# A change to a kernel

A Trainium2 kernel in Tile. Each change is traced through the code before it is run; then its result is given, and at the end why.

## The inputs

From the reference program:

~~~python
D_MODEL = 1024
BATCH = 1
SEQ = 512
DEPTH = 1
CHUNK = 64
HEAD_DIM = 64
H_SB = 8
H_CH = 8
W_SB = H_SB * HEAD_DIM
W_CH = H_CH * HEAD_DIM
MIX_WIDTH = W_SB + W_CH
LOOKBACK = 8
BAND = (LOOKBACK + 1) * CHUNK
REL_CLIP = 128
Q_BLOCK = 128
D_FF = 2816
PLE_DIM = 256
EPS = 1e-6
NEG_INF = -1e30
kernel_name = "hybrid_stickbreak_chunkattn_macaron_block"
_drawn_inputs = setup_inputs
def setup_inputs(seed: int = 0) -> dict:
    key = jax.random.key(seed)
    ks = jax.random.split(key, 24)
    f32 = jnp.float32
    def w(k, shape, fan_in):
        return jax.random.normal(k, shape, f32) * (fan_in ** -0.5)
    def gain(k, n):
        return 1.0 + 0.05 * jax.random.normal(k, (DEPTH, n), f32)
    return {
        "x": jax.random.normal(ks[0], (BATCH, SEQ, D_MODEL), f32),
        "p": jax.random.normal(ks[1], (DEPTH, BATCH, SEQ, PLE_DIM), f32),
        "g_ffn1_pre": gain(ks[2], D_MODEL),
        "g_ffn1_post": gain(ks[3], D_MODEL),
        "w_ffn1_gate": w(ks[4], (DEPTH, D_MODEL, D_FF), D_MODEL),
        "w_ffn1_up": w(ks[5], (DEPTH, D_MODEL, D_FF), D_MODEL),
        "w_ffn1_down": w(ks[6], (DEPTH, D_FF, D_MODEL), D_FF),
        "g_mix_pre": gain(ks[7], D_MODEL),
        "g_mix_post": gain(ks[8], D_MODEL),
        "w_in": w(ks[9], (DEPTH, D_MODEL, 3 * MIX_WIDTH), D_MODEL),
        "g_out_sb": gain(ks[10], W_SB),
        "g_out_ch": gain(ks[11], W_CH),
        "rel_bias": 0.02 * jax.random.normal(ks[12], (DEPTH, H_CH, 2 * REL_CLIP + 1), f32),
        "w_out": w(ks[13], (DEPTH, MIX_WIDTH, D_MODEL), MIX_WIDTH),
        "g_ffn2_pre": gain(ks[14], D_MODEL),
        "g_ffn2_post": gain(ks[15], D_MODEL),
        "w_ffn2_gate": w(ks[16], (DEPTH, D_MODEL, D_FF), D_MODEL),
        "w_ffn2_up": w(ks[17], (DEPTH, D_MODEL, D_FF), D_MODEL),
        "w_ffn2_down": w(ks[18], (DEPTH, D_FF, D_MODEL), D_FF),
        "w_ple_proj": w(ks[19], (DEPTH, PLE_DIM, D_MODEL), PLE_DIM),
        "w_ple_gate": w(ks[20], (DEPTH, D_MODEL, D_MODEL), D_MODEL),
        "g_ple_post": gain(ks[21], D_MODEL),
    }
def setup_inputs(seed=0):
    import zlib
    import numpy as np
    out = dict(_drawn_inputs(seed))
    spreads = {}
    factors = {'rel_bias': 8.0, 'g_ffn2_pre': 2.837, 'g_ffn2_post': 4.064, 'g_ple_post': 2.999}
    for name, (base, spread) in spreads.items():
        noise = np.random.default_rng([zlib.crc32(name.encode()), seed]).standard_normal(out[name].shape)
        drawn = base * np.exp(spread * noise) if base else spread * noise
        out[name] = __import__('jax').numpy.asarray(drawn.astype(out[name].dtype))
    for name, factor in factors.items():
        out[name] = (out[name] * factor).astype(out[name].dtype)
    return out
~~~

## The kernel

This version passes the check below. Parts that the changes do not touch are left out, as marked.

~~~python
from contextlib import ExitStack, contextmanager
import numpy as np
import concourse.bass as bass
import concourse.tile as tile
from concourse import mybir
from concourse._compat import with_exitstack
F32 = mybir.dt.float32
F32R = mybir.dt.float32r
I32 = mybir.dt.int32
AF = mybir.ActivationFunctionType
ALU = mybir.AluOpType
PSUM = bass.MemoryType.PSUM
P = 128
T = 512
HT = 256
D = 1024
KD = 8
DFF = 2816
KF = 22
EPS = 1e-6
LOOK = 3
RAW = 2
LAG_T = 3
LAG_AV = 5
START = 15
FILL = (2, 4, 3, 4, 3, 3, 2, 2, 4, 3, 2, 2, 3, 3, 2, 3, 4, 3, 2, 0, 4, 3, 2, 2, 2, 3, 4, 3, 4, 3, 3, 2, 3, 2, 1, 3, 3, 4, 4, 3, 2, 4, 2, 3, 3, 2, 4, 2, 3, 3, 1, 1, 1, 4, 3, 1, 3, 0, 0, 1, 0, 1, 1, 0, 1, 0, 0, 0, 0)
G_F1PRE, G_F1POST, G_MPRE, G_MPOST, G_F2PRE, G_F2POST, G_SB, G_CH = 0, 8, 16, 24, 32, 40, 48, 52
HALVES = ((0, HT), (HT, T))
PLAIN = 4
PAIRS = (KF - PLAIN) // 2
GROUPS = ((0, PLAIN), (4, 10), (10, 16), (16, KF))
BUILD = 3
GAPS = (("U0", 0), ("U2", 0), ("U4", 0), ("U3", 0), ("U6", 0), ("U5", 0), ("s0", 2), ("s2", 0), ("U1", 0))
ORDER = (0, 1, 2, 4, 3, 6, 5)
LAST = 6
N1, Q1A, Q1B, NMA, NMB = (1, 25, 35), (13, 20), (8, 21), (34, 51), (68, 81)
QMA, QMB, N2A, N2B, Q2A, Q2B = (7, 13), (14, 21), (45, 73), (74, 77), (14, 21), (9, 14)
NO0, NO1 = (1, 6, 2), (5, 4)
DUP = True
ACT_SCALE = (0, 1)
B_AT, B_FIRST, NEXT_AT = 5, 0, (5, 7, 7, 7)
WARM = 9
TAIL_ROOT = 3
PLAN = (("v", 0, 0), ("v", 0, 1), ("qk", 2), ("qk", 3), ("v", 1, 0), ("qk", 4), ("qk", 5), ("qk", 6), ("v", 1, 1), ("qk", 7))
@with_exitstack
def block_kernel(ctx, tc, xT, pT, gains, ident_d, bias_d, wgu1, wst1, wd1, wdst1, wqk, wv, wo, wgu2, wst2, wd2, wdst2, wpp, wpg, gple, out):
    nc = tc.nc
    pe, act, dve, pool = nc.tensor, nc.scalar, nc.vector, nc.gpsimd
    cp = ctx.enter_context(tc.tile_pool(name="const", bufs=1))
    wp = ctx.enter_context(tc.tile_pool(name="wp", bufs=4))
    up = ctx.enter_context(tc.tile_pool(name="up", bufs=1))
    up.tile([P, 48], F32, name="place", tag="place", bufs=1)
    tp = ctx.enter_context(tc.tile_pool(name="tp", bufs=4))
    pp = ctx.enter_context(tc.tile_pool(name="pp", bufs=2, space=PSUM))
    ctx.enter_context(tc.manual_schedule(engines={mybir.EngineType.PE}))
    h = cp.tile([P, KD, T], F32, name="h")
    ident = cp.tile([P, P], F32, name="ident")
    ones = cp.tile([P, P], F32, name="ones")
    gt = cp.tile([P, 64], F32, name="gt")
    acc = cp.tile([P, T], F32, name="acc")
    Rpre = cp.tile([P, T], F32, name="Rpre")
    eps = cp.tile([P, 1], F32, name="eps")
    Rc, rq = cp.tile([P, 4], F32, name="Rc"), cp.tile([P, 8], F32, name="rq")
    Rq, nRq = rq[:, 0:4], rq[:, 4:8]
    def psum(tag, name, cols=T):
        return pp.tile([P, cols], F32, name=name, tag=tag, bufs=2)
    def tmp(name, tag):
        return tp.tile([P, T], F32, name=name, tag=f"t{tag}", bufs=1)
    def small(name):
        return tp.tile([P, 4], F32, name=name, tag=name.rstrip("01"), bufs=1)
    def gcol(base, k):
        return gt[:, base + k:base + k + 1]
    chunks = []
    def ffn_order():
        items = []
        for p in range(PAIRS):
            items.append((p,))
            for g in range(1, len(GROUPS) - 1):
                if p == (GROUPS[g][1] - PLAIN) // 2:
                    items += [(g, q) for q in range(2)]
        places = {7 * n + 2 * i: ("p", op, item) for n, item in enumerate(items) for i, op in enumerate(ORDER)}
        plain = [("d", 0, m) for m in range(KD)]
        for place, d in zip((-2, -1, 1, 3, 5), plain[3:]):
            places[place] = d
        for n, step in zip((9, 11, 13), (("e", len(GROUPS) - 1, 0), ("e", len(GROUPS) - 1, 1), ("more", 0, 0))):
            places[7 * len(items) - 7 + n] = step
        return [("e", 0, m) for m in range(3)] + [places[i] for i in sorted(places)]
    ffn_steps = ffn_order()
    def ffn_chunks(w_gu, w_st, w_d, w_dst, first=0):
        chunks.extend((w_gu[c], 1024) for c in range(first, 4 + 2 * PLAIN - 4))
        for kind, a, b in ffn_steps:
            if kind == "more":
                continue
            if kind != "p":
                chunks.append((w_d[a, b], (GROUPS[a][1] - GROUPS[a][0]) * P))
            elif len(b) == 1:
                chunks.append((w_st[b[0]], (a, b, 1024)))
            else:
                chunks.append((w_dst[b[0] - 1, b[1]], (a, b, 768)))
        chunks.extend((w_d[len(GROUPS) - 1, m], (GROUPS[-1][1] - GROUPS[-1][0]) * P) for m in range(KD - LAST, KD))
    ffn_chunks(wgu1, wst1, wd1, wdst1)
    mixer_at = len(chunks)
    qk_chunks = [(wqk[g, i, j], 1024) for g in range(2) for i in range(4) for j in range(2)]
    v_chunks = [(wv[g, i, c], 1024) for g in range(2) for i in range(2) for c in range(2)]
    chunks.extend(qk_chunks[:4])
    for kind, *at in PLAN:
        if kind == "qk":
            chunks.extend(qk_chunks[2 * at[0]:2 * at[0] + 2])
        else:
            chunks.extend(v_chunks[4 * at[0] + 2 * at[1]:4 * at[0] + 2 * at[1] + 2])
    out_chunks = [(wo[g, c], 1024) for g in range(2) for c in range(4)]
    lead_chunks = [(wgu2[c], 1024) for c in range(4)]
    chunks.extend(out_chunks[:4 + B_FIRST] + lead_chunks + out_chunks[4 + B_FIRST:])
    lead_at = len(chunks) - 8 + B_FIRST
    ffn_chunks(wgu2, wst2, wd2, wdst2, 4)
    deep = set(range(mixer_at, lead_at + 8 - B_FIRST))
    ple_at = len(chunks)
    chunks.append((pT, 1024))
    chunks.extend((wpp[c], 1024) for c in range(2))
    chunks.extend((wpg[c], 1024) for c in range(8))
    deep.update(range(ple_at, len(chunks)))
    raws, splits, marks = {}, {}, {}
    tp.tile([P, 8], F32, name="pad", tag="pad", bufs=1)
    pos, n_dma, n_split = [0], [0], [0]
    SUMS = {0: ("x", (0, 0), (1, 0)), 1: ("r", (0, 1), None), 2: ("x", None, (1, 1)), 3: ("x", None, (0, 1)),
            4: ("y", (1, 1), (1, 0)), 5: ("x", None, None), 6: ("y", None, None)}
    running = {}
    def emit_dma(cuts=1, queues=(nc.sync,)):
        i = n_dma[0]
        src, n = chunks[i]
        n_dma[0] += 1
        if isinstance(n, tuple):
            op, item, n = n
            kind, block, _ = SUMS[op]
            if block is None:
                return
            r = wp.tile([P, 1024], F32, name=f"w{kind}{i}", tag=f"w{kind}", bufs={"x": 3, "y": 1, "r": RAW}[kind])
            nc.sync.dma_start(out=r[:, :n], in_=src[block[0], block[1]])
            if kind == "r":
                raws[i] = r
            else:
                running[kind, item] = r
            return
        tag = "wx" if i in deep and (i - (ple_at if i >= ple_at else mixer_at)) % 5 < 3 else "wr"
        r = wp.tile([P, 1024], F32, name=f"wr{i}", tag=tag, bufs={"wx": 3, "wr": RAW}[tag])
        for q in range(cuts):
            queues[q % len(queues)].dma_start(out=r[:, q * n // cuts:(q + 1) * n // cuts], in_=src[:, q * n // cuts:(q + 1) * n // cuts])
        raws[i] = r
    apart = {lead_at + j: None for j in range(4)}
    def emit_split(cuts=1, between=None):
        i = n_split[0]
        src, n = chunks[i]
        n_split[0] += 1
        add = None
# ... lines 155 to 160 left out
        if i in apart:
            splits[i] = apart[i]()
            for q, (hi, lo) in enumerate(zip(*splits[i])):
                split_to(hi[:], lo[:], r[:, q * T:(q + 1) * T])
            return
        if i in late:
            hi, lo = late[i]()
        else:
            hi, lo = (wp.tile([P, 1024], F32R, name=f"w{q}{i}", tag=f"w{q}", bufs=4) for q in "hl")
        for q in range(cuts):
            a, b = q * n // cuts, (q + 1) * n // cuts
            with behind("evac"):
                marks["split"] = split_to(hi[:, a:b], lo[:, a:b], r[:, a:b])
            if between is not None and q == 0:
                between()
        splits[i] = (hi, lo)
        if add is not None:
            sum_in(r[:, :n], src[add[0], add[1]])
    def sum_in(r, block):
        pool.dma_start(out=r, in_=block, accum_op=ALU.add)
    late = {}
    def ensure(i):
        i = min(i, len(chunks) - 1)
        while n_split[0] <= i:
            while n_dma[0] < min(n_split[0] + (5 if n_dma[0] in deep else RAW), len(chunks)):
                emit_dma()
            emit_split()
    def get(look=LOOK):
        while pos[0] in apart:
            pos[0] += 1
        i = pos[0]
        pos[0] += 1
        ensure(i + look)
        return splits.pop(i)
    pending = []
    def at(n, fn):
        pending.append([n, fn])
    def mm3(ps, hi, lo, mh, ml, start, stop, skip=False):
        pe.matmul(ps, hi, mh, start=start, stop=False, skip_group_check=skip)
        pe.matmul(ps, hi, ml, start=False, stop=False, skip_group_check=skip)
        pe.matmul(ps, lo, mh, start=False, stop=stop, skip_group_check=skip)
        for item in list(pending):
            item[0] -= 1
            if item[0] == 0:
                pending.remove(item)
                item[1]()
    def chain(name, a, c0, c1, n, R, root=False):
        b0, b1 = c0 // P, c1 // P
        ps = psum("T", f"{name}_ss", 4)
        for b in range(b0, b1):
            pe.matmul(ps[:, b:b + 1], a[:, b * P:(b + 1) * P], ones[:, 0:1], start=True, stop=True)
        rsqrt(ps, b0, b1, n, R, root)
    def rsqrt(ps, b0, b1, n, R, root=False):
# ... lines 214 to 237 left out
    def preload(ins):
        marks["table"] = ins
        with behind("table"):
            act.activation(small("nx")[:, 0:1], eps[:], AF.Sqrt)
    def bcast(name, R, c0, c1, tag="T"):
        ps = psum(tag, f"{name}_rb")
# ... lines 244 to 251 left out
        return ps
    def add_sq(name, src, first, c0, c1):
        if first:
            act.activation(acc[:, c0:c1], src, AF.Square)
        else:
            q = tmp(f"{name}_sq", 2)
            marks["sq"] = (act.activation(q[:, c0:c1], src, AF.Square).ins,
                           dve.tensor_tensor(acc[:, c0:c1], acc[:, c0:c1], q[:, c0:c1], ALU.add).ins)
    def split_to(hi, lo, src, g=None):
        if g is None:
            a = act.copy(hi, src)
            b = dve.tensor_tensor(lo, src, hi.bitcast(F32), ALU.subtract)
        else:
            a = act.activation(hi, src, AF.Copy, scale=g)
            b = dve.scalar_tensor_tensor(lo, src, g, hi.bitcast(F32), ALU.mult, ALU.subtract)
        return a.ins, b.ins
    @contextmanager
    def behind(*names):
        with ExitStack() as stack:
            for name in names:
                for ins in marks.get(name, ()):
                    stack.enter_context(tc.issue_after(ins))
            yield
    def split_h(u, k, c0, c1, gpre):
        return split_to(u[0][:, k, c0:c1], u[1][:, k, c0:c1], h[:, k, c0:c1], None if gpre is None else gcol(gpre, k))
    def squares(name, c0, c1):
        for k in range(KD):
            add_sq(f"{name}_{k}", h[:, k, c0:c1], k == 0, c0, c1)
    def both_squares(name):
        for hf, (c0, c1) in enumerate(HALVES):
            squares(f"{name}{hf}", c0, c1)
    def pre_norm(name, c0, c1, n_sum, n_bcast, root=True, then=None):
        def sums():
            chain(name, acc, c0, c1, D, Rc, root)
        def spread():
            ps = bcast(name, Rc, c0, c1)
            act.copy(Rpre[:, c0:c1], ps[:, c0:c1])
            if then is not None:
                then()
        at(n_sum, sums)
        at(n_bcast, spread)
    def post(name, f, c0, c1, n_sum, n_bcast, gpost, u=None, gpre=None, then=None):
        R = []
        def sums():
            R.append(small("post_R"))
            chain(name, acc, c0, c1, D, R[0], True)
        def spread():
            ps = bcast(name, R[0], c0, c1)
            for k in range(KD):
                t = tmp(f"{name}_t{k}", k % 2)
                dve.scalar_tensor_tensor(t[:, c0:c1], f[:, k, c0:c1], gcol(gpost, k), ps[:, c0:c1], ALU.mult, ALU.mult)
                dve.tensor_tensor(h[:, k, c0:c1], h[:, k, c0:c1], t[:, c0:c1], ALU.add)
                marks[name, k] = split_h(u, k, c0, c1, gpre)
            if then is not None:
                then()
        at(n_sum, sums)
        at(n_bcast, spread)
    def big(name, at, dtype=F32R):
        return up.tile([P, KD, T], dtype, name=name, tag=f"u{at}")
    def new_u(name, a, b):
        return [big(f"{name}_hi", a), big(f"{name}_lo", b)]
# ... lines 313 to 316 left out
        for hf, (c0, c1) in enumerate(halves):
# ... lines 318 to 335 left out
    def ffn(name, u, sp, pl, go, gpre, sa, sb, fa):
        U, W = {}, {}
        def unit(nm, tag, bufs=1, dtype=F32):
            return sp.tile([P, 1024], dtype, name=f"{name}_{nm}", tag=tag, bufs=bufs)
        def half4(t):
            return t.rearrange("p (k c) -> p k c", k=4)
        def two(t):
            return t.rearrange("p (a c) -> p a c", a=2)
        for tag, gap in GAPS:
            if gap:
                sp.tile([P, 8 * gap], F32, name=f"{name}_gap{tag}", tag=f"gap{tag}", bufs=1)
            for q in "hl":
                unit(f"at{tag}{q}", (f"s{q}{tag[1]}" if tag[0] == "s" else f"{tag}{q}"), 1, F32R)
        def block(i, j):
            return W["un"][:, 4 * j:4 * j + 4, HT * i:HT * (i + 1)]
        def normed(i, j):
            if "un" not in W:
                W["un"] = big(f"{name}_un", fa, F32)
            for k in range(4 * j, 4 * j + 4):
                c = slice(HT * i, HT * (i + 1))
                dve.scalar_tensor_tensor(W["un"][:, k, c], h[:, k, c], gcol(gpre, k), Rpre[:, c], ALU.mult, ALU.mult)
        def operand(i, src):
            hi, lo = (half4(unit(f"U{i}{q}", f"U{i}{q}", 1, F32R)) for q in "hl")
            marks["built"] = split_to(hi, lo, src)
            U[i] = hi, lo
        def work(q):
            W[q] = half4(unit(f"w{q}", "b", 3))
            return W[q]
        def s1():
            dve.tensor_tensor(work(1), block(1, 1), block(1, 0), ALU.subtract)
            operand(2, W[1])
        def s2():
            dve.scalar_tensor_tensor(work(2), W[1], -1.0, block(0, 0), ALU.mult, ALU.subtract)
        def s4():
            dve.scalar_tensor_tensor(work(4), W[2], -1.0, block(0, 1), ALU.mult, ALU.subtract)
            operand(4, W[4])
            with behind("built"):
                operand(3, W[2])
        def s3():
            dve.tensor_tensor(work(3), block(0, 0), block(1, 0), ALU.subtract)
            operand(6, W[3])
        s, grp = {}, {}
        def s_tiles(m):
            if m < PLAIN:
                return [two(unit(f"s{q}{m}", f"s{q}{m}", 1, F32R)) for q in "hl"]
            tag = {0: "s{}2", 2: "s{}0", 4: "U1{}"}[m - GROUPS[-1][0]]
            return [two(unit(f"s{q}{m}", tag.format(q), 1, F32R)) for q in "hl"]
        V = {op: {} for op in range(7)}
        def keep_blocks(g, r, bt):
            if r == 0:
                grp[g] = [big(f"{name}_v{q}{g}", at)[:].rearrange("p a c -> p (a c)") for q, at in enumerate((sb, fa))]
                grp[g] += [unit(f"v{tag}{g}", tag, 1, F32R) for tag in ("sh0", "sl0", "sh2")]
            v0, v1, v2, v3, v4 = grp[g]
            def entries(t, c0, n):
                return t[:, c0:c0 + 512 * n].rearrange("p (h o c) -> p h o c", h=2, o=n)
            e2 = entries(v2, 0, 2) if r == 2 else entries(v1, 2048 + 1024 * r, 2)
            e4 = entries(v1, 0, 4) if r == 2 else entries(v0, 2048 * r, 4)
            e1 = entries(v4, 0, 1) if r == 2 else entries(v3, 512 * r, 1)
            b4 = bt.rearrange("p a (t c) -> p (a t) c", t=2)
            split_to(e2[:, 0], e2[:, 1], b4[:, 0::2])
            w = half4(unit(f"vw{g}{r}", "b", 3))
            dve.tensor_tensor(w[:, 0:2], b4[:, 0::3], b4[:, 1:2].broadcast_to([P, 2, HT]), ALU.subtract)
            dve.scalar_tensor_tensor(w[:, 2], w[:, 1], -1.0, b4[:, 0], ALU.mult, ALU.subtract)
            dve.scalar_tensor_tensor(w[:, 3], w[:, 2], -1.0, b4[:, 2], ALU.mult, ALU.subtract)
            split_to(e4[:, 0], e4[:, 1], w)
            split_to(e1[:, 0], e1[:, 1], b4[:, 3:4])
            for e, ops in ((e2, (0, 1)), (e4, (6, 2, 3, 4)), (e1, (5,))):
                for i, op in enumerate(ops):
                    V[op][r] = e[:, 0, i], e[:, 1, i]
        def keep(m, b, c0=0, c1=T, t0=0, t1=2):
            g = next(g for g, (k0, k1) in enumerate(GROUPS) if k0 <= m < k1)
            if 0 < g < len(GROUPS) - 1:
                return keep_blocks(g, (m - GROUPS[g][0]) // 2, b)
            if m not in s:
                hi, lo = s_tiles(m)
                for q in range(2):
                    s[m + q] = hi[:, q, :], lo[:, q, :]
                s[m, m + 1] = hi, lo
            hi, lo = s[m, m + 1]
            return split_to(hi[:, t0:t1, c0:c1], lo[:, t0:t1, c0:c1], b[:, t0:t1, c0:c1])
        plain_b = {}
        def plain(m, pg, pu):
# ... lines 418 to 430 left out
        steps = [lambda: normed(0, 0), lambda: normed(0, 1), lambda: operand(0, block(0, 0)),
                 lambda: operand(1, block(0, 1)), lambda: normed(1, 0), lambda: normed(1, 1), s1, s2, s4, s3,
                 lambda: operand(5, block(1, 1))]
        def build():
            if steps:
                with behind("split", "norm", "plain", "built"):
                    steps.pop(0)()
        def whole():
            for c in range(2):
                plain(c, pl[2 * c], pl[2 * c + 1])
            marks.pop("built", None)
            for _ in range(2):
                build()
# ... lines 444 to 446 left out
        st, waiting, done = {}, [], {0}
        def kept(p, bt):
            m = PLAIN + 2 * p
            if any(k1 <= m for g, (_, k1) in enumerate(GROUPS) if g not in done):
                waiting.append((m, bt))
            else:
                keep(m, bt)
        def banks(op, item):
            d = st.setdefault(item, {})
            if op in (0, 1, 2):
                d["abc"[op]] = psum("ABz"[op], f"{name}_{'abc'[op]}{'_'.join(map(str, item))}")
            return d, d["a"], d["abcacaa"[op]]
        def product(op, item):
            if len(item) == 2:
                return down_product(op, item)
            p, = item
            d, a, ps = banks(op, item)
            while op not in U:
                build()
            hi, lo = get(0)
            uh, ul = U[op]
            for t in range(2):
                for k in range(4):
                    q = slice((4 * t + k) * P, (4 * t + k + 1) * P)
                    mm3(ps[:, t * HT:(t + 1) * HT], hi[:, q], lo[:, q], uh[:, k, :], ul[:, k, :],
                        op < 3 and t == 0 and k == 0, t == 1 and k == 3, skip=True)
            if op == 1:
                g0 = d["g0"] = tmp(f"{name}_g0{p}", p % 2)
                marks["evac"] = (act.copy(g0[:], ps[:]).ins, dve.tensor_tensor(g0[:], a[:], g0[:], ALU.add).ins)
                act.activation(g0[:], g0[:], AF.Silu)
            elif op == 2:
                d["y"] = sp.tile([P, T], F32, name=f"{name}_y{p}", tag="y", bufs=2)
                marks["evac"] = act.copy(d["y"][:], ps[:]).ins,
            elif op == 3:
                x = tmp(f"{name}_x{p}", 3)
                marks["evac"] = (act.copy(x[:], d["c"][:]).ins, dve.tensor_tensor(x[:], a[:], x[:], ALU.add).ins)
                d["bt"] = two(unit(f"b{PLAIN + 2 * p}", "b", 3))
                out(d["bt"][:, :, :HT], x, d["g0"])
                if p == PAIRS - 1:
                    keep(PLAIN + 2 * p, d["bt"], 0, HT)
            elif op == 6:
                marks["evac"] = dve.tensor_tensor(d["y"][:], a[:], d["y"][:], ALU.add).ins,
            elif op == 5:
                g1 = tmp(f"{name}_g1{p}", 2)
                if p < PAIRS - 1:
                    marks["evac"] = act.activation(g1[:], a[:], AF.Silu).ins,
                    out(d["bt"][:, :, HT:], d["y"], g1)
                    kept(p, st.pop(item)["bt"])
                    ensure(pos[0] - 1 + LOOK)
                    return
                for t in range(2):
                    c = slice(t * HT, (t + 1) * HT)
                    act.activation(g1[:, c], a[:, c], AF.Silu)
                    dve.scalar_tensor_tensor(d["bt"][:, t, HT:], d["y"][:, c], -1.0, g1[:, c], ALU.mult, ALU.mult)
                    marks["evac"] = keep(PLAIN + 2 * p, d["bt"], HT, T, t, t + 1)
                preload(marks["evac"])
            ensure(pos[0] - 1 + LOOK)
        SIGNS = {0: (0, 0, ALU.add), 1: (0, 0, ALU.add), 2: (1, 1, ALU.subtract), 3: (0, 1, ALU.subtract),
                 4: (0, 1, ALU.subtract), 6: (1, 1, ALU.subtract), 5: (1, 0, ALU.add)}
        def down_product(op, item):
            g, q = item
            _, _, ps = banks(op, item)
            hi, lo = get(0)
            at_ = [(t, k) for t in range(2) for k in range(2)] + [(t, 2) for t in range(2)]
            for t, k in at_:
                c = slice((3 * t + k) * P, (3 * t + k + 1) * P)
                mm3(ps[:, t * HT:(t + 1) * HT], hi[:, c], lo[:, c], *V[op][k],
                    op < 3 and (t, k) == (0, 0), (t, k) == (1, 2), skip=True)
            i, n, sign = SIGNS[op]
            dst = f[:, 2 * q + 4 * n:2 * q + 4 * n + 2, HT * i:HT * (i + 1)]
            marks["evac"] = dve.tensor_tensor(dst, dst, two(ps), sign).ins,
            if op == ORDER[-1] and q == 1:
                done.add(g)
                for m, bt in waiting:
                    keep(m, bt)
                waiting.clear()
            ensure(pos[0] - 1 + LOOK)
        def out(dst, x, g):
            dve.scalar_tensor_tensor(dst, two(x), -1.0, two(g), ALU.mult, ALU.mult)
        def down(ps, w, g, c0, c1, ks=None, last=True):
            hi, lo = w
            k0, k1 = GROUPS[g]
            for k in ks or range(k0, k1):
                q = slice((k - k0) * P, (k - k0 + 1) * P)
                sh, sl = s[k]
                mm3(ps[:, c0:c1], hi[:, q], lo[:, q], sh[:, c0:c1], sl[:, c0:c1],
                    k == k0, k == k1 - 1, skip=ks is not None)
        def f_out(ps, m, c0, c1):
            dve.tensor_tensor(f[:, m, c0:c1], f[:, m, c0:c1], ps[:, c0:c1], ALU.add)
            add_sq(f"{name}_f{m}_{c0}", f[:, m, c0:c1], m == 0, c0, c1)
        def used(nm, i):
            return lambda: [unit(f"{nm}{q}", f"U{i}{q}", 1, F32R) for q in "hl"]
        base = pos[0] + 2 * (PLAIN - 2)
        with_chunk = [step for step in ffn_steps if step[0] != "more"]
        for n, (kind, x, y) in enumerate(with_chunk):
            if kind == "e" and x and y == 0:
                late[base + n] = used(f"e{y}", y)
        for j, i in enumerate((2, 4, 3, 6, 5, 0)):
            late[base + len(with_chunk) + j] = used(f"last{j}", i)
        for m in range(2, PLAIN):
            pair = []
            for c in range(2):
                hi, lo = get()
                ps = psum("zA"[m % 2], f"{name}_p{m}_{c}")
                for k in range(KD):
                    mm3(ps[:], hi[:, k * P:(k + 1) * P], lo[:, k * P:(k + 1) * P],
                        u[0][:, k, :], u[1][:, k, :], k == 0, k == KD - 1)
                pair.append(ps)
            plain(m, *pair)
        for n in range(len(steps)):
            at(1 + BUILD * n, build)
        f, head = big(f"{name}_f", sa, F32), []
        def begun(w, ps, g, y):
            k0, k1 = GROUPS[g]
            cut = k0 + 2 if g == 0 else k1 - 2
            if g and y:
                down(ps, w, g, 0, T, range(k0, k0 + 2))
                more.append(lambda: down(ps, w, g, 0, T, range(k0 + 2, cut)))
            else:
                down(ps, w, g, 0, T, range(k0, cut))
            return lambda c0=0, c1=T, ks=range(cut, k1): down(ps, w, g, c0, c1, ks)
        more = []
        for kind, x, y in ffn_steps:
            if kind == "p":
                product(x, y)
                continue
            if kind == "more":
                more.pop()()
                continue
            w, ps = get(), psum("BBz"[y] if kind == "e" else "zB"[y % 2], f"{name}_d{x}{y}")
            if kind == "e":
                head.append((ps, begun(w, ps, x, y)))
                if x == 0 and y == 2:
                    for m, (ps, rest) in enumerate(head):
                        rest()
                        act.copy(f[:, m, :], ps[:])
                    head = []
                continue
            down(ps, w, x, 0, T)
            act.copy(f[:, y, :], ps[:])
        for _, rest in head:
            rest(0, HT)
        for k in range(KF - 2, KF):
            for _, rest in head:
                rest(HT, T, (k,))
        for y, (ps, _) in enumerate(head):
            f_out(ps, y, 0, T)
        last = [get() for _ in range(LAST)]
        marks.pop("evac")
        ensure(pos[0] + 3)
        def tail(hf):
            c0, c1 = HALVES[hf]
            for j in range(LAST):
                m = KD - LAST + j
                ps = psum("Az"[(m + hf) % 2], f"{name}_dt{m}_{hf}")
                down(ps, last[j], len(GROUPS) - 1, c0, c1)
                f_out(ps, m, c0, c1)
        tail(0)
        return f, tail
    dve.memset(ones[:], 1.0)
    pool.memset(eps[:], EPS)
    warm = psum("T", "warm", P)
    for _ in range(WARM):
        pe.matmul(warm[:], ones[:], ones[:], start=True, stop=True)
    u = new_u("u1", 0, 1)
    def first_x():
        with behind("split"):
            marks["evac"] = split_h(u, 0, 0, T, G_F1PRE)
    for j in range(4):
        if j == 0:
            nc.sync.dma_start(out=gt[:, :56], in_=gains)
        nc.sync.dma_start(out=h[:, 2 * j, :], in_=xT[2 * j * P:(2 * j + 1) * P, :])
        if j < RAW:
            emit_dma(1 if j else 2, (nc.sync,) if j else (nc.scalar, nc.sync))
# ... lines 621 to 630 left out
        else:
            nc.sync.dma_start(out=ident[:], in_=ident_d)
    for base in (G_F1POST, G_F2POST):
        dve.tensor_scalar(gt[:, base:base + 8], gt[:, base:base + 8], 0.5, None, ALU.mult)
    def begin_f1(done):
        def first_squares():
            with behind("first"):
                squares("n1", 0, T)
        at(N1[0], first_squares)
        pre_norm("n1", 0, T, *N1[1:], root=False, then=done)
    pl, go = ffn_lead("f1", u, [(0, T)], begin_f1)
    with tc.tile_pool(name="s1", bufs=1, reuse_waits="tile") as sp:
        f, tail = ffn("f1", u, sp, pl, go, G_F1PRE, 0, 1, 2)
        um = new_u("um", 1, 2)
        post("q1a", f, 0, HT, *Q1A, G_F1POST, um, G_MPRE)
        tail(1)
    with tc.tile_pool(name="mx", bufs=1, reuse_waits="tile") as mp:
        vt = {}
        qk_w = [get(3 - j) for j in range(4)]
        pq = [psum("Az"[c // 2], f"pj00{c}") for c in range(4)]
        post("q1b", f, HT, T, *Q1B, G_F1POST, um, G_MPRE, then=lambda: both_squares("nm"))
        pre_norm("nma", 0, HT, *NMA)
        pre_norm("nmb", HT, T, *NMB, then=lambda: first_heads())
        for hf, (c0, c1) in enumerate(HALVES):
            order = [(k, c) for k in range(KD) for c in range(4)]
            if hf:
                order[16:] = [(k, c) for c in range(4) for k in range(4, KD)]
            for k, c in order:
                hi, lo = qk_w[c]
                mm3(pq[c][:, c0:c1], hi[:, k * P:(k + 1) * P], lo[:, k * P:(k + 1) * P],
                    um[0][:, k, c0:c1], um[1][:, k, c0:c1], k == 0, k == KD - 1)
        def first_heads():
            dve.tensor_scalar(Rq[:], Rc[:], 0.125, None, ALU.mult)
            dve.tensor_scalar(nRq[:], Rc[:], -0.125, None, ALU.mult)
            with behind("sq"):
                qks[0], qks[1] = qk_out(0, 0, pq[:2]), qk_out(0, 1, pq[2:])
        def qk_out(g, i, pss):
            top, bot = slice(0, 64), slice(64, P)
            def tile_(name):
                return mp.tile([P, T], F32R, name=f"{name}{g}{i}", tag=name, bufs=2)
# ... lines 671 to 708 left out
        def values(g, i, tag):
            t = mp.tile([P, 4, 4, 2, 64], F32R, name=f"v{g}{i}", tag="v", bufs=3)
# ... lines 711 to 726 left out
        def scores(g, hd, qi, qk):
            qd, ql, ks = qk
            r = hd % 2
            w = T - qi * P
            ps = psum("z", f"z{g}{hd}{qi}")
            pe.matmul(ps[:, :w], qd[r][:, qi * P:(qi + 1) * P], ks[r][:, qi * P:], start=True, stop=False)
            pe.matmul(ps[:, :w], ql[r][:, qi * P:(qi + 1) * P], ks[r][:, qi * P:], start=False, stop=True)
            return ps, w
        def a_tile(g, hd, qi):
            return mp.tile([P, T - qi * P], F32, name=f"a{g}{hd}{qi}", tag=f"a{qi}", bufs=2)
        def weights_sb(hd, qi, qk):
            ps, w = scores(0, hd, qi, qk)
            nm = f"{hd}{qi}"
            be = mp.tile([P, T], F32, name=f"be{nm}", tag="be", bufs=2)
            fa = mp.tile([P, T], F32, name=f"fa{nm}", tag="fa", bufs=2)
# ... lines 742 to 752 left out
        def weights_ch(hd, qi, qk):
            if qi == 0:
                bias_t[hd] = mp.tile([P, T], F32, name=f"bi{hd}", tag="fa", bufs=2)
# ... lines 756 to 759 left out
            zb = mp.tile([P, T], F32, name=f"zb{nm}", tag="be", bufs=2)
            a = a_tile(1, hd, qi)
            mx, sm = (mp.tile([P, 1], F32, name=f"{q}{nm}", tag=q, bufs=2) for q in ("mx", "sm"))
# ... lines 763 to 771 left out
        def turn(g, hd, j, aw):
            w = (j + 1) * P
            pt = psum("T", f"pt{g}{hd}{j}")
            for qi in range(j + 1):
                pe.transpose(pt[:, qi * P:(qi + 1) * P], aw[qi][:, (j - qi) * P:(j - qi + 1) * P], ident[:])
            th = mp.tile([P, T], F32R, name=f"th{g}{hd}{j}", tag="th", bufs=3)
            tl = mp.tile([P, T], F32R, name=f"tl{g}{hd}{j}", tag="tl", bufs=3)
            marks["turn"] = split_to(th[:, :w], tl[:, :w], pt[:, :w], None)
            return th, tl
        def attend(g, hd, j, th, tl):
# ... lines 782 to 792 left out
            if hd == 0:
                o_raw[g] = mp.tile([P, 4, T], F32, name=f"oraw{g}", tag="v" if g else "ob", bufs=3 if g else 1)
# ... lines 795 to 800 left out
        def norm_a(g):
            o_R[g] = small(f"Ro{g}")
            chain(f"no{g}", acc, 0, T, 512, o_R[g], root=g == 1)
        def norm_b(g):
            ps = bcast(f"no{g}", o_R[g], 0, T, "T")
            if g:
                halves = [mp.tile([P, 2, 2, T], F32R, name=f"oB{q}", tag=tag, bufs=n) for q, (tag, n) in enumerate((("v", 3), ("ob", 1)))]
# ... lines 808 to 815 left out
        def norm_c(g, i, rb):
            t = o_raw[g][:, i, :]
            dve.scalar_tensor_tensor(t, t, gcol(G_CH if g else G_SB, i), rb[:], ALU.mult, ALU.mult)
            marks["o"] = split_to(*o_n[g][i], t)
        pw, w_o, mix_f = {}, {}, []
        def w_out(m, ps, kk, c0, c1, start, stop):
            hi, lo = w_o[m // 2, kk]
            for k in range(4):
                q = ((m % 2) * 4 + k) * P
                oh, ol = o_n[kk][k]
                mm3(ps, hi[:, q:q + P], lo[:, q:q + P], oh[:, c0:c1], ol[:, c0:c1],
                    start and k == 0, stop and k == 3, skip=True)
                yield
        def mix_out(m, hf):
            f = mix_f[0]
            c0, c1 = HALVES[hf]
# ... lines 832 to 843 left out
        def lead_tiles(j):
            t = [mp.tile([P, T], F32R, name=f"lead{j}{q}", tag=tags[j][q], bufs=tags[j][4]) for q in range(4)]
            return t[:2], t[2:]
# ... lines 847 to 863 left out
        def fill(n):
            for _ in range(n):
                next(work, None)
        def work_list():
            for n, (kind, *at) in enumerate(PLAN):
                yield from project(*at) if kind == "qk" else values(*at, "A" if n else "B")
            mix_f.append(big("fm", 1, F32))
            yield from w_out_a()
        work = work_list()
        items, turned = {}, {}
# ... lines 874 to 914 left out
        def prefetch(i, k):
            with behind(("qmb", k)):
                ensure(i)
        for i, k in enumerate(NEXT_AT):
            at(40, lambda i=pos[0] + i, k=k: prefetch(i, k))
        def begin_f2(done):
            post("qmb", f, HT, T, *QMB, G_MPOST, u, G_F2PRE, then=lambda: both_squares("n2"))
            pre_norm("n2a", 0, HT, *N2A)
            pre_norm("n2b", HT, T, *N2B, then=done)
        pl, go = ffn_lead("f2", u, HALVES, begin_f2)
    with tc.tile_pool(name="s2", bufs=1, reuse_waits="tile") as sp:
        f, tail = ffn("f2", u, sp, pl, go, G_F2PRE, 2, 0, 1)
        hs = new_u("hs", 0, 1)
        post("q2a", f, 0, HT, *Q2A, G_F2POST, hs)
        tail(1)
    with tc.tile_pool(name="pl", bufs=1, reuse_waits="tile") as lp:
        e = lp.tile([P, 4, D], F32, name="e")
        ht = lp.tile([P, 4, D], F32, name="ht")
        gb = lp.tile([P, D], F32, name="gb")
        sums = lp.tile([P, 16], F32, name="sums")
        nc.sync.dma_start(out=gb[:], in_=gple.partition_broadcast(P))
        post("q2b", f, HT, T, *Q2B, G_F2POST, hs)
        ph, pl_ = get()
        for fh in range(2):
            hi, lo = get()
            for tb in range(4):
                ps = psum("ABz"[(4 * fh + tb) % 3], f"pe{fh}{tb}")
                for k in range(2):
                    q = slice(k * T + tb * P, k * T + (tb + 1) * P)
                    mm3(ps[:], ph[:, q], pl_[:, q], hi[:, k * T:(k + 1) * T], lo[:, k * T:(k + 1) * T], k == 0, k == 1)
                act.copy(e[:, tb, fh * T:(fh + 1) * T], ps[:])
        def gate(ps, w, tb, k, c0=0, c1=T):
            hi, lo = w[k // 2]
            q = slice(k % 2 * T + c0, k % 2 * T + c1)
            t = slice(tb * P, (tb + 1) * P)
            mm3(ps[:, c0:c1], hs[0][:, k, t], hs[1][:, k, t], hi[:, q], lo[:, q], k == 0, k == KD - 1)
        def gate_out(ps, fh, tb, c0=0, c1=T, final=False, gx=None):
# ... lines 952 to 966 left out
        def turn_h(tb, c):
            ps = psum("z", f"ht{tb}{c}")
            for k in range(4):
                pe.transpose(ps[:, k * P:(k + 1) * P], h[:, 4 * c + k, tb * P:(tb + 1) * P], ident[:])
            act.copy(ht[:, tb, c * T:(c + 1) * T], ps[:])
        ws = [get() for _ in range(4)]
        for hf in range(2):
# ... lines 974 to 982 left out
        for tb in range(4):
            R = small("post_R")
            gx = lp.tile([P, T], F32, name=f"gx{tb}", tag="gx", bufs=2)
# ... lines 986 to 991 left out
            for c0, c1 in ((0, T), (T, D)) if tb < 3 else ((0, T), (T, T + HT), (T + HT, D)):
                src = e[:, tb, c0:c1] if c0 < T else gx[:, c0 - T:c1 - T]
                dve.scalar_tensor_tensor(e[:, tb, c0:c1], src, R[:, tb:tb + 1], ht[:, tb, c0:c1], ALU.mult, ALU.add)
                nc.sync.dma_start(out=out[tb * P:(tb + 1) * P, c0:c1], in_=e[:, tb, c0:c1])
_ARGS = ["xT", "pT", "gains", "ident", "bias", "wgu1", "wst1", "wd1", "wdst1", "wqk", "wv", "wo", "wgu2", "wst2", "wd2", "wdst2", "wpp", "wpg", "gple"]
def _cols(g):
    return np.asarray(g).reshape(-1, P).T
def _gate_up(a, b):
    w = np.stack([np.asarray(a)[0], np.asarray(b)[0]])
    w = w.reshape(2, KD, P, KF, P)
    lead = w[:, :, :, :2].reshape(2, 4, 2, P, 2, P).transpose(1, 3, 2, 4, 0, 5).reshape(4, P, KD * P)
    rest = w[:, :, :, 2:PLAIN].transpose(3, 0, 2, 1, 4).reshape(2 * PLAIN - 4, P, KD * P)
    w = w[:, :, :, PLAIN:].reshape(2, 2, 4, P, PAIRS, 2, P).transpose(4, 0, 1, 3, 5, 2, 6)
    return np.concatenate([lead, rest]), w.reshape(PAIRS, 2, 2, P, KD * P)
def _down(w):
    w = np.asarray(w)[0].reshape(KF, P, KD, P)
    a = np.zeros((len(GROUPS), KD, P, 6, P), np.float32)
    for g, (k0, k1) in enumerate(GROUPS):
        a[g, :, :, :k1 - k0] = w[k0:k1].transpose(2, 1, 0, 3)
    b = [w[k0:k1].reshape(3, 2, P, 2, 2, 2, P).transpose(4, 3, 1, 2, 5, 0, 6) for k0, k1 in GROUPS[1:-1]]
    return a.reshape(len(GROUPS), KD, P, 6 * P), np.stack(b).reshape(len(b), 2, 2, 2, P, 6 * P)
def _bias_tiles(rel):
    r = np.arange(P)[:, None]
    c = np.arange(T)[None, :]
    idx = np.clip(c - r, -128, 128) + 128
    idx = np.where((c < 64) & (r >= 64), 257, idx)
    tab = np.concatenate([np.asarray(rel)[0], np.full((8, 1), -1e30, np.float32)], axis=1)
    return tab[:, idx]
def _layout(i):
    a = {}
    a["xT"] = np.asarray(i["x"])[0][::-1].T
    a["pT"] = np.asarray(i["p"])[0, 0][::-1].T.reshape(2, P, T).transpose(1, 0, 2).reshape(P, 2 * T)
    a["gains"] = np.concatenate([_cols(i[n]) for n in (
        "g_ffn1_pre", "g_ffn1_post", "g_mix_pre", "g_mix_post", "g_ffn2_pre", "g_ffn2_post",
        "g_out_sb", "g_out_ch")], axis=1)
# ... lines 1027 to 1047 left out
def kernel(**inputs):
# ... lines 1049 to 1053 left out
    for name in _ARGS:
        a = np.ascontiguousarray(laid[name])
        arrays[f"in_{name}_dram"] = a
        args.append(nc.dram_tensor(f"in_{name}_dram", a.shape, mybir.dt.from_np(a.dtype), kind="ExternalInput").ap())
    args.append(nc.dram_tensor("out_0_dram", (T, D), F32, kind="ExternalOutput").ap())
# ... lines 1059 to 1063 left out
~~~

## The check

Each version is built for the chip and then run in the instruction-level simulator with its race detector on. The run must end, and the outputs must be finite and agree with the reference within bounds. A version can fail by a data race, a semaphore race, a deadlock, NaN or inf, wrong values, a read of memory that it has not written, or a refusal by the build. The simulator fills memory that was never written with NaN and refuses most reads of bytes that still belong to an earlier tile. Tile gives a tile its slot at its first write; tiles of one tag take their slots in the order in which the code first writes them, while other ready work may be reordered; a deadlock over slots is found when the kernel is built.

## Change 1, to the kernel above

~~~diff
--- before.py
+++ after.py
@@ -28,11 +28,10 @@
 HALVES = ((0, HT), (HT, T))
 PLAIN = 4
 PAIRS = (KF - PLAIN) // 2
-GROUPS = ((0, PLAIN), (4, 10), (10, 16), (16, KF))
+GROUPS = ((0, PLAIN), (4, 10), (10, 16), (16, 20), (20, KF))
 BUILD = 3
 GAPS = (("U0", 0), ("U2", 0), ("U4", 0), ("U3", 0), ("U6", 0), ("U5", 0), ("s0", 2), ("s2", 0), ("U1", 0))
 ORDER = (0, 1, 2, 4, 3, 6, 5)
-LAST = 6
 N1, Q1A, Q1B, NMA, NMB = (1, 25, 35), (13, 20), (8, 21), (34, 51), (68, 81)
 QMA, QMB, N2A, N2B, Q2A, Q2B = (7, 13), (14, 21), (45, 73), (74, 77), (14, 21), (9, 14)
 NO0, NO1 = (1, 6, 2), (5, 4)
@@ -82,22 +81,27 @@
         plain = [("d", 0, m) for m in range(KD)]
         for place, d in zip((-2, -1, 1, 3, 5), plain[3:]):
             places[place] = d
-        for n, step in zip((9, 11, 13), (("e", len(GROUPS) - 1, 0), ("e", len(GROUPS) - 1, 1), ("more", 0, 0))):
-            places[7 * len(items) - 7 + n] = step
-        return [("e", 0, m) for m in range(3)] + [places[i] for i in sorted(places)]
-    ffn_steps = ffn_order()
+        end = 7 * len(items) + 6
+        x, y = items[-2:]
+        late_ops = [places.pop(7 * (len(items) - n) + 2 * i) for n in (2, 1) for i in (5, 6)]
+        for n, m in enumerate((0, 1, 4, 5, 2, 3, 6, 7)):
+            places[7 * len(items) - 5 + 2 * (n // 2) + n % 2 / 2 + 0.25] = ("t", 0, m)
+        steps = [("e", 0, m) for m in range(3)] + [places[i] for i in sorted(places)]
+        (x6, x5, y6, y5), t = late_ops, [("t", 1, m) for m in range(KD)]
+        return steps, [x6, x5, *t[4:6], y6, *t[0:2], y5, *t[6:8], *t[2:4]]
+    ffn_steps, ffn_rest = ffn_order()
     def ffn_chunks(w_gu, w_st, w_d, w_dst, first=0):
         chunks.extend((w_gu[c], 1024) for c in range(first, 4 + 2 * PLAIN - 4))
-        for kind, a, b in ffn_steps:
-            if kind == "more":
-                continue
-            if kind != "p":
-                chunks.append((w_d[a, b], (GROUPS[a][1] - GROUPS[a][0]) * P))
+        for kind, a, b in ffn_steps + ffn_rest:
+            if kind == "t":
+                if (a, b) == (0, 0):
+                    chunks.extend((w_d[KD + c], 1024) for c in range(2))
+            elif kind != "p":
+                chunks.append((w_d[b], PLAIN * P))
             elif len(b) == 1:
                 chunks.append((w_st[b[0]], (a, b, 1024)))
             else:
-                chunks.append((w_dst[b[0] - 1, b[1]], (a, b, 768)))
-        chunks.extend((w_d[len(GROUPS) - 1, m], (GROUPS[-1][1] - GROUPS[-1][0]) * P) for m in range(KD - LAST, KD))
+                chunks.append((w_dst[b[0] - 1, b[1]], (a, b, (GROUPS[b[0]][1] - GROUPS[b[0]][0]) * P)))
     ffn_chunks(wgu1, wst1, wd1, wdst1)
     mixer_at = len(chunks)
     qk_chunks = [(wqk[g, i, j], 1024) for g in range(2) for i in range(4) for j in range(2)]
@@ -134,8 +138,11 @@
             kind, block, _ = SUMS[op]
             if block is None:
                 return
-            r = wp.tile([P, 1024], F32, name=f"w{kind}{i}", tag=f"w{kind}", bufs={"x": 3, "y": 1, "r": RAW}[kind])
-            nc.sync.dma_start(out=r[:, :n], in_=src[block[0], block[1]])
+            if i in late_raw:
+                r = late_raw[i]()
+            else:
+                r = wp.tile([P, 1024], F32, name=f"w{kind}{i}", tag=f"w{kind}", bufs={"x": 3, "y": 1, "r": RAW}[kind])
+            nc.sync.dma_start(out=r[:, :n], in_=src[block[0], block[1]][:, :n])
             if kind == "r":
                 raws[i] = r
             else:
@@ -175,10 +182,10 @@
                 between()
         splits[i] = (hi, lo)
         if add is not None:
-            sum_in(r[:, :n], src[add[0], add[1]])
+            sum_in(r[:, :n], src[add[0], add[1]][:, :n])
     def sum_in(r, block):
         pool.dma_start(out=r, in_=block, accum_op=ALU.add)
-    late = {}
+    late, late_raw = {}, {}
     def ensure(i):
         i = min(i, len(chunks) - 1)
         while n_split[0] <= i:
@@ -378,8 +385,7 @@
         def s_tiles(m):
             if m < PLAIN:
                 return [two(unit(f"s{q}{m}", f"s{q}{m}", 1, F32R)) for q in "hl"]
-            tag = {0: "s{}2", 2: "s{}0", 4: "U1{}"}[m - GROUPS[-1][0]]
-            return [two(unit(f"s{q}{m}", tag.format(q), 1, F32R)) for q in "hl"]
+            return [two(unit(f"s{q}{m}", f"U1{q}", 1, F32R)) for q in "hl"]
         V = {op: {} for op in range(7)}
         def keep_blocks(g, r, bt):
             if r == 0:
@@ -397,9 +403,17 @@
             dve.tensor_tensor(w[:, 0:2], b4[:, 0::3], b4[:, 1:2].broadcast_to([P, 2, HT]), ALU.subtract)
             dve.scalar_tensor_tensor(w[:, 2], w[:, 1], -1.0, b4[:, 0], ALU.mult, ALU.subtract)
             dve.scalar_tensor_tensor(w[:, 3], w[:, 2], -1.0, b4[:, 2], ALU.mult, ALU.subtract)
-            split_to(e4[:, 0], e4[:, 1], w)
-            split_to(e1[:, 0], e1[:, 1], b4[:, 3:4])
-            for e, ops in ((e2, (0, 1)), (e4, (6, 2, 3, 4)), (e1, (5,))):
+            parts = [(e2, (0, 1)), (e4, (6, 2, 3, 4)), (e1, (5,))]
+            if g == len(GROUPS) - 2:
+                e3, e6 = entries(v0, 1536 * r, 3), entries(v4, 512 * r, 1)
+                split_to(e3[:, 0], e3[:, 1], w[:, 1:4])
+                split_to(e1[:, 0], e1[:, 1], b4[:, 3:4])
+                split_to(e6[:, 0], e6[:, 1], w[:, 0:1])
+                parts[1:2] = [(e3, (2, 3, 4)), (e6, (6,))]
+            else:
+                split_to(e4[:, 0], e4[:, 1], w)
+                split_to(e1[:, 0], e1[:, 1], b4[:, 3:4])
+            for e, ops in parts:
                 for i, op in enumerate(ops):
                     V[op][r] = e[:, 0, i], e[:, 1, i]
         def keep(m, b, c0=0, c1=T, t0=0, t1=2):
@@ -507,11 +521,11 @@
             g, q = item
             _, _, ps = banks(op, item)
             hi, lo = get(0)
-            at_ = [(t, k) for t in range(2) for k in range(2)] + [(t, 2) for t in range(2)]
-            for t, k in at_:
-                c = slice((3 * t + k) * P, (3 * t + k + 1) * P)
+            n = (GROUPS[g][1] - GROUPS[g][0]) // 2
+            for t, k in [(t, k) for t in range(2) for k in range(2)] + [(t, k) for k in range(2, n) for t in range(2)]:
+                c = slice((n * t + k) * P, (n * t + k + 1) * P)
                 mm3(ps[:, t * HT:(t + 1) * HT], hi[:, c], lo[:, c], *V[op][k],
-                    op < 3 and (t, k) == (0, 0), (t, k) == (1, 2), skip=True)
+                    op < 3 and (t, k) == (0, 0), (t, k) == (1, n - 1), skip=True)
             i, n, sign = SIGNS[op]
             dst = f[:, 2 * q + 4 * n:2 * q + 4 * n + 2, HT * i:HT * (i + 1)]
             marks["evac"] = dve.tensor_tensor(dst, dst, two(ps), sign).ins,
@@ -531,18 +545,29 @@
                 sh, sl = s[k]
                 mm3(ps[:, c0:c1], hi[:, q], lo[:, q], sh[:, c0:c1], sl[:, c0:c1],
                     k == k0, k == k1 - 1, skip=ks is not None)
-        def f_out(ps, m, c0, c1):
+        last, begun_half = [], set()
+        def last_part(hf, m):
+            if not last:
+                last.extend([get(), get()])
+            c0, c1 = HALVES[hf]
+            hi, lo = last[m // 4]
+            ps = psum(("TB" if hf == 0 else "Bz")[m % 2], f"{name}_dt{m}_{hf}")
+            k0, k1 = GROUPS[-1]
+            for k in range(k0, k1):
+                q = slice((m % 4 * 2 + k - k0) * P, (m % 4 * 2 + k - k0 + 1) * P)
+                sh, sl = s[k]
+                mm3(ps[:, c0:c1], hi[:, q], lo[:, q], sh[:, c0:c1], sl[:, c0:c1], k == k0, k == k1 - 1)
             dve.tensor_tensor(f[:, m, c0:c1], f[:, m, c0:c1], ps[:, c0:c1], ALU.add)
-            add_sq(f"{name}_f{m}_{c0}", f[:, m, c0:c1], m == 0, c0, c1)
+            add_sq(f"{name}_f{m}_{c0}", f[:, m, c0:c1], hf not in begun_half, c0, c1)
+            begun_half.add(hf)
         def used(nm, i):
             return lambda: [unit(f"{nm}{q}", f"U{i}{q}", 1, F32R) for q in "hl"]
         base = pos[0] + 2 * (PLAIN - 2)
-        with_chunk = [step for step in ffn_steps if step[0] != "more"]
-        for n, (kind, x, y) in enumerate(with_chunk):
-            if kind == "e" and x and y == 0:
-                late[base + n] = used(f"e{y}", y)
-        for j, i in enumerate((2, 4, 3, 6, 5, 0)):
-            late[base + len(with_chunk) + j] = used(f"last{j}", i)
+        n = next(n for n, step in enumerate(ffn_steps) if step[0] == "t")
+        y = next(n for n, step in enumerate(ffn_steps) if step[:2] == ("p", 4) and step[2] == (len(GROUPS) - 2, 1))
+        late_raw[base + y] = lambda: unit("ylast", "U0h", 1)
+        for j, i in enumerate((2, 4)):
+            late[base + n + j] = used(f"last{j}", i)
         for m in range(2, PLAIN):
             pair = []
             for c in range(2):
@@ -556,52 +581,29 @@
         for n in range(len(steps)):
             at(1 + BUILD * n, build)
         f, head = big(f"{name}_f", sa, F32), []
-        def begun(w, ps, g, y):
-            k0, k1 = GROUPS[g]
-            cut = k0 + 2 if g == 0 else k1 - 2
-            if g and y:
-                down(ps, w, g, 0, T, range(k0, k0 + 2))
-                more.append(lambda: down(ps, w, g, 0, T, range(k0 + 2, cut)))
-            else:
-                down(ps, w, g, 0, T, range(k0, cut))
-            return lambda c0=0, c1=T, ks=range(cut, k1): down(ps, w, g, c0, c1, ks)
-        more = []
         for kind, x, y in ffn_steps:
             if kind == "p":
                 product(x, y)
                 continue
-            if kind == "more":
-                more.pop()()
+            if kind == "t":
+                last_part(x, y)
                 continue
             w, ps = get(), psum("BBz"[y] if kind == "e" else "zB"[y % 2], f"{name}_d{x}{y}")
             if kind == "e":
-                head.append((ps, begun(w, ps, x, y)))
-                if x == 0 and y == 2:
-                    for m, (ps, rest) in enumerate(head):
-                        rest()
+                down(ps, w, 0, 0, T, range(0, 2))
+                head.append((ps, w))
+                if y == 2:
+                    for m, (ps, w) in enumerate(head):
+                        down(ps, w, 0, 0, T, range(2, PLAIN))
                         act.copy(f[:, m, :], ps[:])
-                    head = []
                 continue
             down(ps, w, x, 0, T)
             act.copy(f[:, y, :], ps[:])
-        for _, rest in head:
-            rest(0, HT)
-        for k in range(KF - 2, KF):
-            for _, rest in head:
-                rest(HT, T, (k,))
-        for y, (ps, _) in enumerate(head):
-            f_out(ps, y, 0, T)
-        last = [get() for _ in range(LAST)]
-        marks.pop("evac")
-        ensure(pos[0] + 3)
-        def tail(hf):
-            c0, c1 = HALVES[hf]
-            for j in range(LAST):
-                m = KD - LAST + j
-                ps = psum("Az"[(m + hf) % 2], f"{name}_dt{m}_{hf}")
-                down(ps, last[j], len(GROUPS) - 1, c0, c1)
-                f_out(ps, m, c0, c1)
-        tail(0)
+        def tail():
+            for kind, x, y in ffn_rest:
+                (product if kind == "p" else last_part)(x, y)
+            marks.pop("evac")
+            ensure(pos[0] + 3)
         return f, tail
     dve.memset(ones[:], 1.0)
     pool.memset(eps[:], EPS)
@@ -643,7 +645,7 @@
         f, tail = ffn("f1", u, sp, pl, go, G_F1PRE, 0, 1, 2)
         um = new_u("um", 1, 2)
         post("q1a", f, 0, HT, *Q1A, G_F1POST, um, G_MPRE)
-        tail(1)
+        tail()
     with tc.tile_pool(name="mx", bufs=1, reuse_waits="tile") as mp:
         vt = {}
         qk_w = [get(3 - j) for j in range(4)]
@@ -926,7 +928,7 @@
         f, tail = ffn("f2", u, sp, pl, go, G_F2PRE, 2, 0, 1)
         hs = new_u("hs", 0, 1)
         post("q2a", f, 0, HT, *Q2A, G_F2POST, hs)
-        tail(1)
+        tail()
     with tc.tile_pool(name="pl", bufs=1, reuse_waits="tile") as lp:
         e = lp.tile([P, 4, D], F32, name="e")
         ht = lp.tile([P, 4, D], F32, name="ht")
@@ -1005,11 +1007,14 @@
     return np.concatenate([lead, rest]), w.reshape(PAIRS, 2, 2, P, KD * P)
 def _down(w):
     w = np.asarray(w)[0].reshape(KF, P, KD, P)
-    a = np.zeros((len(GROUPS), KD, P, 6, P), np.float32)
-    for g, (k0, k1) in enumerate(GROUPS):
-        a[g, :, :, :k1 - k0] = w[k0:k1].transpose(2, 1, 0, 3)
-    b = [w[k0:k1].reshape(3, 2, P, 2, 2, 2, P).transpose(4, 3, 1, 2, 5, 0, 6) for k0, k1 in GROUPS[1:-1]]
-    return a.reshape(len(GROUPS), KD, P, 6 * P), np.stack(b).reshape(len(b), 2, 2, 2, P, 6 * P)
+    a = np.zeros((KD + 2, P, KD * P), np.float32)
+    a[:KD, :, :PLAIN * P] = w[:PLAIN].transpose(2, 1, 0, 3).reshape(KD, P, PLAIN * P)
+    a[KD:] = w[GROUPS[-1][0]:].reshape(2, P, 2, 4, P).transpose(2, 1, 3, 0, 4).reshape(2, P, KD * P)
+    b = np.zeros((len(GROUPS) - 2, 2, 2, 2, P, 6 * P), np.float32)
+    for g, (k0, k1) in enumerate(GROUPS[1:-1]):
+        t = w[k0:k1].reshape((k1 - k0) // 2, 2, P, 2, 2, 2, P).transpose(4, 3, 1, 2, 5, 0, 6)
+        b[g, ..., :(k1 - k0) * P] = t.reshape(2, 2, 2, P, (k1 - k0) * P)
+    return a, b
 def _bias_tiles(rel):
     r = np.arange(P)[:, None]
     c = np.arange(T)[None, :]
~~~

### Trace

1. The hunks, in order.
 - `GROUPS`: the last group (16,22) becomes (16,20) and (20,22). `LAST` goes.
 - `ffn_order`: pops four late products, places eight `("t", 0, m)` steps at fractional places, and returns `steps` plus a rest list.
 - `ffn_chunks`: walks both lists. The first "t" step adds two 1024-column chunks, and other "t" steps add none.
 - `emit_dma`: a `late_raw` lookup for the sum tiles (tags `wx`, `wy`, `wr`), and DMA sources cut to `:n`.
 - `emit_split`: the accumulate DMA source is cut to `:n`.
 - `s_tiles`: m=20 goes to tags `U1h`/`U1l`.
 - `keep_blocks`: a new layout over v0, v1, v3 and v4 for group 3.
 - `down_product`: block count `n` is 2 or 3.
 - `last_part` replaces `f_out` and `tail(hf)`. PSUM tags are T/B for half 0 and B/z for half 1.
 - `late` and `late_raw` keys: `U2`, `U4` and `U0h` slots.
 - The step loop, `tail()`, its two callers, and `_down` on the host.

2. Order of steps. `items` appends group g after p = (k1-4)//2, which is 3, 6, 8 for groups 1, 2, 3. The list is 0,1,2,3,(1,0),(1,1),4,5,6,(2,0),(2,1),7,8,(3,0),(3,1), so 15 items. Call (3,0) X (index 13, places 91 to 103) and (3,1) Y (index 14, places 98 to 110). `late_ops` pops 101, 103, 108, 110, which are X6, X5, Y6, Y5. "t" places are 100.25, 100.75, 102.25, 102.75, 104.25, 104.75, 106.25, 106.75.
 The end of `steps`, with Y1 at index k: Y1 (k), t0, t1, Y2 (k+3), t4, t5, Y4 (k+6), t2, t3, Y3 (k+9), t6, t7. The rest is X6, X5, t, t, Y6, t, t, Y5, then four t.

3. Do the "t" steps read finished values of `f`? Half 0 of f0,1 takes ops 0 and 1 of X (91, 93), before t0 and t1. f4,5 takes X4 and X3 (97, 99), before t4. f2,3 takes Y0 and Y1, before t2. f6,7 takes Y4 and Y3 (106), before t6. Half 1: X6 precedes t(1,4) and t(1,5), X5 precedes t(1,0), Y6 precedes t(1,6), Y5 precedes t(1,2). `SIGNS` closes this: each dst index agrees.

4. Does `um` (tags u1, u2) overwrite group 3's kept blocks while the tail still reads them? The spread of `post("q1a", ...)` writes `um` inside `tail()`. The tail's products are only ops 6 and 5. In group 3 those come from `e6 = entries(v4, 512 * r, 1)` and `e1` in v3, both in pool `sp`. Ops 0 to 4 sit in v0 and v1, and Y3, the last of them, is issued before the tail. The pool `s1` stays open around `tail()`. Closed.

5. Bounds in `keep_blocks`: r is 0 or 1. e3 ends at 1536+1536=3072 of 4096, e2 at 2048+2048=4096, e1 and e6 at 1024 of 1024. `w[:, 1:4]` carries ops 2, 3, 4 and `w[:, 0:1]` op 6, matching `(6, 2, 3, 4)`. v2 is not written for group 3, so it takes no slot. m=16 waits until Y-type item (2,1) ends at place 82. m=18 is kept at 89, before X0 at 91. This holds.

6. Weight packing. `_down` gives the last group [c, P, m%4, k, 128], and `last_part` reads `(m % 4 * 2 + k - k0) * P`. Group 3 packs (t, k) with n=2, and `down_product` reads `(n * t + k) * P`. The chunk length is 512 for group 3 and 768 for groups 1 and 2. These agree.

7. `s[20]` in `U1h`/`U1l`: operand 1's last reader is op 1 of p=8 (place 86), and the first write of s20 is in op 3 of p=8 (place 92). PSUM: a, b, c of X and Y use A, B, z with two banks each. Half-0 parts use T and B, and the b tiles are evacuated by their own op. Half-1 parts use B and z after c's last use at op 4. No bank is held across a later need.

8. `late[base + n + j]`: n is the index of t0, k+1. Every step before it owns one chunk, so the keys base+k+1 and base+k+2 are the two last-group chunks. U2 and U4 are last read at places 88 and 90, earlier than either chunk's first use. Correct.

9. Which chunk does `late_raw[base + y]` name? `y` is the step index of `("p", 4, (3, 1))`, and step 2 gives k+6. Chunk indices instead: Y1 k, the t pair k+1 and k+2, Y2 k+3, Y4 k+4, Y3 k+5, X6 k+6. Four "t" steps precede Y4 but supply only two chunks, since t4 and t5 add nothing. The key is therefore X6's chunk, two past Y4's. At X6, `SUMS[6]` is `("y", None, None)`, so `if block is None: return` leaves before `if i in late_raw`. The lambda for `ylast` is never called.

10. Does Y4 need that tile? Its DMA falls to the other arm: tag `wy`, with `bufs={"x": 3, "y": 1, "r": RAW}`. X4 has already placed a tile there, kept in `running["y", (3, 0)]`. After X4's split the table's third field (1, 0) is accumulated into it by `sum_in`, and X6, which loads nothing, is the op that consumes that sum. (Lines 155 to 160, where `r` and `add` are chosen, are left out; X6 has no DMA of its own, and `SUMS` gives its kind as "y".)
 Earlier items are safe: op 6 of item n is at 7n+10, op 4 of item n+1 at 7n+13. In the last pair the change moves X6 from 101 to after Y3 (106), while Y4 remains at 104.

11. Can the slot come free another way? Y4's DMA, the first write of the second `wy` tile, needs X's `wy` tile released, which needs X6's split to have read it. X6's split is emitted after Y4's, because `emit_split` goes by `n_split` in chunk order. Reordering of ready work on ACT or DVE does not help: both splits write tags `wh` and `wl`, whose tiles are first written in code order, so X6's `wh` tile cannot be written before Y4's. Y4's split needs Y4's DMA. The ring is: Y4 DMA waits for X6 split, which waits for Y4 split, which waits for Y4 DMA. Other tags do not break it: `wx` has three slots, enough for p=8, X and Y, and `wh`/`wl` have four.

12. Weighing. The arithmetic, PSUM tags and kept blocks hold. The one fault is the `late_raw` key, counted in steps rather than chunks. It leaves two live sums for one `wy` slot, on every schedule and already in the first FFN. The builder's slot pass should be the first to meet it, before any value is computed. The forecast is a deadlock found at build.

Verdict before the run: it deadlocks (chance of passing: 4 in 100).

### Result

The version deadlocked.

~~~text
DeadlockException: Deadlock detected!
Tile wy117_3678 (needed by I-3679, InstDMACopy from kernel.py::145) is waiting for a slot of tag 'wy' of pool 'wp' (bufs=1); all of that tag's slots are held by wy110_3509.
Tile wr124_3809 (needed by I-3810, InstDMACopy from kernel.py::154) is waiting for a slot of tag 'wx' of pool 'wp' (bufs=3); all of that tag's slots are held by wr123_3807, wx104_3326, wx111_3540.
Tile wr131_4400 (needed by I-4401, InstDMACopy from kernel.py::154) is waiting for a slot of tag 'wr' of pool 'wp' (bufs=2); all of that tag's slots are held by wr126_3854, wr127_3873.
If the tiles on a line above must be live at the same time, raise bufs= for their tag or give some of them another tag.
  line 1064, in kernel: with tile.TileContext(nc, schedule_with_timeline_sim=True) as tc:
~~~

## Trying a fix

Steps 9 to 11 found it. `wy117` is Y4's tile, first chunk base 8 plus 109. The `late_raw` key names chunk 119, X6's, so Y4 asks tag `wy`, whose one slot X4's `wy110` keeps for X6. The key must count chunks; the `wx` and `wr` lines follow from the stall.

~~~diff
--- before.py
+++ after.py
@@ -565,5 +565,6 @@
         base = pos[0] + 2 * (PLAIN - 2)
         n = next(n for n, step in enumerate(ffn_steps) if step[0] == "t")
-        y = next(n for n, step in enumerate(ffn_steps) if step[:2] == ("p", 4) and step[2] == (len(GROUPS) - 2, 1))
+        owners = [step for step in ffn_steps if step[0] != "t"]
+        y = 2 + owners.index(("p", 4, (len(GROUPS) - 2, 1)))
         late_raw[base + y] = lambda: unit("ylast", "U0h", 1)
         for j, i in enumerate((2, 4)):
~~~

Y4's key becomes 117 in the first FFN, so its sum takes `U0h`, last read as operand 0 by p=8 at place 84, and lives until Y6. X4's sum keeps `wy`. Chunk 124 still waits for `wx` until X5's split at 120, but that split no longer waits on it. No SBUF tag is added. What remains is a fault later in the tail that the deadlock hid, in values or in a race over the reused tiles. Chance of passing: 79 in 100.

The patched version passed the check.

The patched version passed, though it was not run on a chip. The run confirms that the corrected key removes the deadlock and that no second fault lay behind it for the check. The patch cures the fault: Y4's sum goes to `U0h`, as the change meant, with no order added and no part of the change given up. One sentence before the run misleads: X5's split never waited on chunk 124. In the failed version it stood behind Y4's split, whose DMA had no `wy` slot. Recording the key in `ffn_chunks`, where chunks are appended, would serve too. That the `wx` and `wr` lines follow from the stall rests partly on the left-out lines of `emit_split`.

## Why change 1 failed

A tag with one slot can hold one live tile, and its next tile waits for the last use of the one before. The `bufs` table sets the count, and the check's text fixes the order of first writes within a tag. In the new `ffn_order` X6 has place 101, ahead of Y4 at 104, until it is popped into the rest list and so comes after Y4. Neither product existed before the change, so step 10's "moves X6 from 101" holds only of the place before that pop.

On a chip. The build stops while the instructions are being ordered, so no program exists and nothing reaches a chip.

The trace in hindsight. Step 9 decided it, with steps 10 and 11 closing the ring. Step 10 rested partly on the left-out lines that choose `r` and `add` in `emit_split`; the message, with X4's tile still held when Y4's is needed, agrees with its reading. The pass of the patched version, changed in this lookup alone, settles for the check the doubts closed in steps 3 to 8: order of `f`, kept blocks, packing, PSUM tags and the `U2`/`U4` keys.

To carry over. When a tile override is keyed by an index into a list of steps, count the chunks that the steps before the key own, since one step may own none or several; then check whether the one-slot tag the override was to relieve must now hold two live tiles.
